# Attention probability transposes for even-layer heads 2 to 6: from TensorE to VectorE block transposes plus SBUF-to-SBUF DMAs, with the value product deferred one head and SBUF rebudgeted

A Trainium2 kernel in Tile, reviewed for correctness before it was run.

## The reference

~~~python
import jax
import jax.numpy as jnp
from jax import lax
import numpy as np
D_MODEL = 2048
BATCH = 1
SEQ = 512
DEPTH = 2
MIX_WIDTH = 2048
CONV_WIDTH = 1024
CONV_KERNEL = 31
MOBA_HEADS = 8
MOBA_HEAD_DIM = 128
MOBA_WIDTH = MOBA_HEADS * MOBA_HEAD_DIM
MOBA_BLOCK = 256
MOBA_TOPK = 3
MOBA_QCHUNK = 32
EVEN_IN = 3 * CONV_WIDTH + 4 * MOBA_WIDTH
DSA_HEADS = 16
DSA_HEAD_DIM = 128
DSA_WIDTH = DSA_HEADS * DSA_HEAD_DIM
Q_LORA = 512
KV_LORA = 256
IDX_HEADS = 16
IDX_DIM = 64
DSA_TOPK_MAX = 256
DSA_QCHUNK = 128
ODD_IN = Q_LORA + KV_LORA + IDX_DIM + IDX_HEADS + DSA_WIDTH
N_EVEN = (DEPTH + 1) // 2
N_ODD = DEPTH // 2
EPS = 1e-6
kernel_name = 'hybrid_conformer_moba_dsa_block'
def _rmsnorm(x, g):
    xf = x.astype(jnp.float32)
    y = xf * lax.rsqrt(jnp.mean(xf * xf, axis=-1, keepdims=True) + EPS)
    return (y * g.astype(jnp.float32)).astype(x.dtype)
def _layernorm(x, g, b):
    xf = x.astype(jnp.float32)
    mu = jnp.mean(xf, axis=-1, keepdims=True)
    xc = xf - mu
    y = xc * lax.rsqrt(jnp.mean(xc * xc, axis=-1, keepdims=True) + EPS)
    return (y * g.astype(jnp.float32) + b.astype(jnp.float32)).astype(x.dtype)
def _split_cols(z, sizes):
    out = []
    off = 0
    for s in sizes:
        out.append(z[..., off:off + s])
        off += s
    return out
def _conformer_conv(a_val, a_gt, w_dw, b_dw, ln_g, ln_b, w_pw, b_pw):
    u = a_val * jax.nn.sigmoid(a_gt)
    y = lax.conv_general_dilated(
        u, w_dw[:, None, :], window_strides=(1,), padding=[(CONV_KERNEL - 1, 0)],
        dimension_numbers=('NWC', 'WIO', 'NWC'), feature_group_count=CONV_WIDTH) + b_dw
    y = jax.nn.silu(_layernorm(y, ln_g, ln_b))
    return y @ w_pw + b_pw
def _moba_attention(q, k, v):
    b, t, h, dh = q.shape
    nb = -(-t // MOBA_BLOCK)
    pad = nb * MOBA_BLOCK - t
    q = q.transpose(0, 2, 1, 3)
    k = jnp.pad(k.transpose(0, 2, 1, 3), ((0, 0), (0, 0), (0, pad), (0, 0)))
    v = jnp.pad(v.transpose(0, 2, 1, 3), ((0, 0), (0, 0), (0, pad), (0, 0)))
    kb = k.reshape(b, h, nb, MOBA_BLOCK, dh)
    vb = v.reshape(b, h, nb, MOBA_BLOCK, dh)
    n_sel = min(MOBA_TOPK, nb - 1)
    scale = dh ** -0.5
    sel = None
    if n_sel > 0:
        k_mean = jnp.mean(kb, axis=3)
        gate = jnp.einsum('bhtd,bhnd->bhtn', q, k_mean)
        cur = jnp.arange(t) // MOBA_BLOCK
        fully_past = jnp.arange(nb)[None, :] < cur[:, None]
        gate = jnp.where(fully_past, gate, -jnp.inf)
        sel = lax.top_k(gate, n_sel)[1]
    bi = jnp.arange(b)[:, None, None, None]
    hi = jnp.arange(h)[None, :, None, None]
    def chunk(c):
        t0 = c * MOBA_QCHUNK
        blk = t0 // MOBA_BLOCK
        qc = lax.dynamic_slice_in_dim(q, t0, MOBA_QCHUNK, axis=2)
        k_own = lax.dynamic_index_in_dim(kb, blk, axis=2, keepdims=False)
        v_own = lax.dynamic_index_in_dim(vb, blk, axis=2, keepdims=False)
        qpos = t0 + jnp.arange(MOBA_QCHUNK)
        kpos = blk * MOBA_BLOCK + jnp.arange(MOBA_BLOCK)
        s_own = jnp.einsum('bhqd,bhsd->bhqs', qc, k_own) * scale
        s_own = jnp.where(kpos[None, :] <= qpos[:, None], s_own, -jnp.inf)
        if n_sel == 0:
            p = jax.nn.softmax(s_own.astype(jnp.float32), axis=-1).astype(v.dtype)
            return jnp.einsum('bhqs,bhsd->bhqd', p, v_own)
        sel_c = lax.dynamic_slice_in_dim(sel, t0, MOBA_QCHUNK, axis=2)
        k_sel = kb[bi, hi, sel_c]
        v_sel = vb[bi, hi, sel_c]
        s_past = jnp.einsum('bhqd,bhqksd->bhqks', qc, k_sel) * scale
        s_past = jnp.where((sel_c < blk)[..., None], s_past, -jnp.inf)
        logits = jnp.concatenate(
            [s_past.reshape(b, h, MOBA_QCHUNK, n_sel * MOBA_BLOCK), s_own], axis=-1)
        p = jax.nn.softmax(logits.astype(jnp.float32), axis=-1).astype(v.dtype)
        p_past = p[..., :n_sel * MOBA_BLOCK].reshape(b, h, MOBA_QCHUNK, n_sel, MOBA_BLOCK)
        p_own = p[..., n_sel * MOBA_BLOCK:]
        return (jnp.einsum('bhqks,bhqksd->bhqd', p_past, v_sel)
                + jnp.einsum('bhqs,bhsd->bhqd', p_own, v_own))
    out = lax.map(chunk, jnp.arange(t // MOBA_QCHUNK))
    return out.transpose(1, 0, 3, 2, 4).reshape(b, t, h * dh)
def _dsa_attention(q_lat, ckv, iq, ik, iw):
    b, t, h, c = q_lat.shape
    k_top = min(DSA_TOPK_MAX, t // 4)
    scale = DSA_HEAD_DIM ** -0.5
    bi = jnp.arange(b)[:, None, None]
    kpos = jnp.arange(t)
    def chunk(ci):
        t0 = ci * DSA_QCHUNK
        qpos = t0 + jnp.arange(DSA_QCHUNK)
        iq_c = lax.dynamic_slice_in_dim(iq, t0, DSA_QCHUNK, axis=1)
        iw_c = lax.dynamic_slice_in_dim(iw, t0, DSA_QCHUNK, axis=1)
        ql_c = lax.dynamic_slice_in_dim(q_lat, t0, DSA_QCHUNK, axis=1)
        idx = jnp.einsum('bqhd,bsd->bqhs', iq_c, ik)
        score = jnp.einsum('bqhs,bqh->bqs', jax.nn.relu(idx), iw_c)
        score = jnp.where(kpos[None, :] <= qpos[:, None], score, -jnp.inf)
        sel = lax.top_k(score, k_top)[1]
        kv = ckv[bi, sel]
        s = jnp.einsum('bqhc,bqkc->bqhk', ql_c, kv) * scale
        s = jnp.where((sel <= qpos[None, :, None])[:, :, None, :], s, -jnp.inf)
        p = jax.nn.softmax(s.astype(jnp.float32), axis=-1).astype(kv.dtype)
        return jnp.einsum('bqhk,bqkc->bqhc', p, kv)
    out = lax.map(chunk, jnp.arange(t // DSA_QCHUNK))
    return out.transpose(1, 0, 2, 3, 4).reshape(b, t, h, c)
def _even_layer(x, norm_g, w_in, b_glu, w_dw, b_dw, ln_g, ln_b, w_pw, b_pw, w_out):
    b, t, _ = x.shape
    z = _rmsnorm(x, norm_g) @ w_in
    a_val, a_gt, a_gate, q, k, v, b_gate = _split_cols(
        z, [CONV_WIDTH, CONV_WIDTH, CONV_WIDTH, MOBA_WIDTH, MOBA_WIDTH, MOBA_WIDTH, MOBA_WIDTH])
    ya = _conformer_conv(a_val + b_glu[:CONV_WIDTH], a_gt + b_glu[CONV_WIDTH:],
                         w_dw, b_dw, ln_g, ln_b, w_pw, b_pw) * jax.nn.silu(a_gate)
    shp = (b, t, MOBA_HEADS, MOBA_HEAD_DIM)
    yb = _moba_attention(q.reshape(shp), k.reshape(shp), v.reshape(shp)) * jax.nn.silu(b_gate)
    return jnp.concatenate([ya, yb], axis=-1) @ w_out
def _odd_layer(x, norm_g, w_in, q_norm, w_qb, kv_norm, w_uk, w_uv, w_iq, ik_g, ik_b, w_out):
    b, t, _ = x.shape
    z = _rmsnorm(x, norm_g) @ w_in
    cq, ckv, ik, iw, gate = _split_cols(z, [Q_LORA, KV_LORA, IDX_DIM, IDX_HEADS, DSA_WIDTH])
    cq = _rmsnorm(cq, q_norm)
    q = (cq @ w_qb).reshape(b, t, DSA_HEADS, DSA_HEAD_DIM)
    q_lat = jnp.einsum('bthd,hdc->bthc', q, w_uk)
    ckv = _rmsnorm(ckv, kv_norm)
    iq = (cq @ w_iq).reshape(b, t, IDX_HEADS, IDX_DIM)
    ik = _layernorm(ik, ik_g, ik_b)
    iw = iw * (IDX_HEADS ** -0.5 * IDX_DIM ** -0.5)
    o_lat = _dsa_attention(q_lat, ckv, iq, ik, iw)
    o = jnp.einsum('bthc,hcd->bthd', o_lat, w_uv).reshape(b, t, DSA_WIDTH)
    return (o * jax.nn.silu(gate)) @ w_out
def setup_inputs(seed: int = 0) -> dict:
    key = jax.random.key(seed)
    ks = jax.random.split(key, 24)
    f32 = jnp.float32
    out_mult = (2.0 * DEPTH) ** -0.5
    def w(k, shape, fan_in, mult=1.0):
        return jax.random.normal(k, shape, f32) * (mult * fan_in ** -0.5)
    def gain(k, shape):
        return 1.0 + 0.02 * jax.random.normal(k, shape, f32)
    def bias(k, shape):
        return 0.02 * jax.random.normal(k, shape, f32)
    return {
        'x': jax.random.normal(ks[0], (BATCH, SEQ, D_MODEL), f32),
        'even_norm': gain(ks[1], (N_EVEN, D_MODEL)),
        'even_w_in': w(ks[2], (N_EVEN, D_MODEL, EVEN_IN), D_MODEL),
        'even_b_glu': bias(ks[3], (N_EVEN, 2 * CONV_WIDTH)),
        'even_w_dw': w(ks[4], (N_EVEN, CONV_KERNEL, CONV_WIDTH), CONV_KERNEL),
        'even_b_dw': bias(ks[5], (N_EVEN, CONV_WIDTH)),
        'even_conv_ln_g': gain(ks[6], (N_EVEN, CONV_WIDTH)),
        'even_conv_ln_b': bias(ks[7], (N_EVEN, CONV_WIDTH)),
        'even_w_pw': w(ks[8], (N_EVEN, CONV_WIDTH, CONV_WIDTH), CONV_WIDTH),
        'even_b_pw': bias(ks[9], (N_EVEN, CONV_WIDTH)),
        'even_w_out': w(ks[10], (N_EVEN, MIX_WIDTH, D_MODEL), MIX_WIDTH, out_mult),
        'odd_norm': gain(ks[11], (N_ODD, D_MODEL)),
        'odd_w_in': w(ks[12], (N_ODD, D_MODEL, ODD_IN), D_MODEL),
        'odd_q_norm': gain(ks[13], (N_ODD, Q_LORA)),
        'odd_w_qb': w(ks[14], (N_ODD, Q_LORA, DSA_WIDTH), Q_LORA),
        'odd_kv_norm': gain(ks[15], (N_ODD, KV_LORA)),
        'odd_w_uk': w(ks[16], (N_ODD, DSA_HEADS, DSA_HEAD_DIM, KV_LORA), DSA_HEAD_DIM),
        'odd_w_uv': w(ks[17], (N_ODD, DSA_HEADS, KV_LORA, DSA_HEAD_DIM), KV_LORA),
        'odd_w_iq': w(ks[18], (N_ODD, Q_LORA, IDX_HEADS * IDX_DIM), Q_LORA),
        'odd_ik_ln_g': gain(ks[19], (N_ODD, IDX_DIM)),
        'odd_ik_ln_b': bias(ks[20], (N_ODD, IDX_DIM)),
        'odd_w_out': w(ks[21], (N_ODD, DSA_WIDTH, D_MODEL), DSA_WIDTH, out_mult),
        'final_norm': gain(ks[22], (D_MODEL,)),
    }
def reference(x, even_norm, even_w_in, even_b_glu, even_w_dw, even_b_dw, even_conv_ln_g,
              even_conv_ln_b, even_w_pw, even_b_pw, even_w_out, odd_norm, odd_w_in, odd_q_norm,
              odd_w_qb, odd_kv_norm, odd_w_uk, odd_w_uv, odd_w_iq, odd_ik_ln_g, odd_ik_ln_b,
              odd_w_out, final_norm):
    for layer in range(DEPTH):
        i = layer // 2
        if layer % 2 == 0:
            x = x + _even_layer(x, even_norm[i], even_w_in[i], even_b_glu[i], even_w_dw[i],
                                even_b_dw[i], even_conv_ln_g[i], even_conv_ln_b[i],
                                even_w_pw[i], even_b_pw[i], even_w_out[i])
        else:
            x = x + _odd_layer(x, odd_norm[i], odd_w_in[i], odd_q_norm[i], odd_w_qb[i],
                               odd_kv_norm[i], odd_w_uk[i], odd_w_uv[i], odd_w_iq[i],
                               odd_ik_ln_g[i], odd_ik_ln_b[i], odd_w_out[i])
    return _rmsnorm(x, final_norm)
_drawn_inputs = setup_inputs
def setup_inputs(seed=0):
    import zlib
    import numpy as np
    out = dict(_drawn_inputs(seed))
    spreads = {}
    factors = {'even_norm': 8.0,
     'even_b_glu': 8.0,
     'even_b_dw': 8.0,
     'even_conv_ln_g': 8.0,
     'even_conv_ln_b': 8.0,
     'even_b_pw': 8.0,
     'odd_norm': 6.607,
     'odd_q_norm': 8.0,
     'odd_kv_norm': 8.0,
     'odd_ik_ln_g': 8.0,
     'odd_ik_ln_b': 8.0,
     'final_norm': 2.824}
    for name, (base, spread) in spreads.items():
        noise = np.random.default_rng([zlib.crc32(name.encode()), seed]).standard_normal(out[name].shape)
        drawn = base * np.exp(spread * noise) if base else spread * noise
        out[name] = jnp.asarray(drawn.astype(out[name].dtype))
    for name, factor in factors.items():
        out[name] = (out[name] * factor).astype(out[name].dtype)
    return out
~~~

## The kernel before

This version passed the check below.

~~~python
from contextlib import ExitStack
import concourse.bass as bass
import concourse.tile as tile
from concourse import mybir
F32 = mybir.dt.float32
F32R = mybir.dt.float32r
I32 = mybir.dt.int32
AF = mybir.ActivationFunctionType
OP = mybir.AluOpType
PSUM = bass.MemoryType.PSUM
DRAM = bass.MemoryType.DRAM
P = 128
T = 512
NT = T // P
DM = 2048
KC = DM // P
CW = 1024
NCW = CW // P
TAPS = 31
HE = 8
HO = 16
HI = 16
DI = 64
KTOP = 128
TKP = 4.0
GI = 4
PIECE = 512
EPS = 1e-6
SCALE = 128.0 ** -0.5
IWS = 1.0 / 32.0
BIG = 3.0e38
OUT = -3.4e38
CUT = -3.3e38
def f32(ap):
    return ap.bitcast(F32)
class Builder:
    def __init__(self, tc, ctx, d, out):
        self.tc = tc
        self.nc = tc.nc
        self.d = d
        self.out = out
        self.t = 30.0
        p = lambda name, **k: ctx.enter_context(tc.tile_pool(name=name, bufs=1, **k))
        self.sb = p("sb")
        self.ps = p("ps", space=PSUM)
        self.dr = p("dr", space=DRAM)
        self.n = 0
        self.marks = []
    def at(self, t):
        self.tc.cur_priority = int(1000 * max(t, 1.0))
    def name(self, s):
        self.n += 1
        return f"{s}_{self.n}"
    BUFS = dict(A1=16, A2=16, G=8, Y=16, T=8, C=8, tmp=4, p=2, wr=4, wh=3, wl=3, u=4, pt=8, row=2, col=24, m8=6)
    def s(self, tag, shape=(P, T), dt=F32):
        return self.sb.tile(list(shape), dt, tag=tag, name=self.name(tag), bufs=self.BUFS[tag])
    PB = dict(g=2, s=2, x=3, o=1)
    def psum(self, tag):
        return self.ps.tile([P, 512], F32, tag="ps" + tag, name=self.name("ps" + tag), bufs=self.PB[tag])
    def const(self, name, shape, dt=F32):
        return self.sb.tile(list(shape), dt, tag="k_" + name, name=name, bufs=1)
    def mm3(self, ps, lh, ll, rh, rl, start, stop, first=False):
        mm = self.nc.tensor.matmul
        if first:
            mm(ps, lh, rh, start=start, stop=False)
            mm(ps, lh, rl, start=False, stop=False)
            return mm(ps, ll, rh, start=False, stop=stop)
        i = mm(ps, lh, rl, start=start, stop=False)
        mm(ps, ll, rh, start=False, stop=False)
        mm(ps, lh, rh, start=False, stop=stop)
        return i
    def split(self, src, th, tl, scale=None):
        nc = self.nc
        if scale is None:
            i = nc.scalar.activation(th, src, AF.Copy)
            nc.vector.tensor_tensor(tl, src, f32(th), op=OP.subtract)
        else:
            i = nc.scalar.activation(th, src, AF.Copy, scale=scale)
            nc.vector.scalar_tensor_tensor(tl, src, scale, f32(th), op0=OP.mult, op1=OP.subtract)
        return getattr(i, "ins", i)
    LEAD = 8.0
    def weights(self, dram, t, tags=("wr", "wh", "wl"), queue=None):
        n = dram.shape[-1]
        self.at(t - self.LEAD)
        raw = self.s(tags[0], (P, PIECE))
        wh = self.s(tags[1], (P, PIECE), F32R)
        wl = self.s(tags[2], (P, PIECE), F32R)
        (queue or self.nc.sync).dma_start(raw[:, :n], dram)
        self.split(raw[:, :n], wh[:, :n], wl[:, :n])
        return wh, wl
    STEP = 0.65
    def gemm(self, dram, xs, m=P, tag="g", n=T):
        nk = len(xs)
        ps = self.psum(tag)
        t0 = self.t
        per = PIECE // P
        cuts = list(range(0, nk, per)) + [nk]
        for k0, k1 in zip(cuts, cuts[1:]):
            nkk = k1 - k0
            wh, wl = self.weights(dram[:, k0 * m:(k0 + nkk) * m], t0 + self.STEP * k0)
            for k in range(nkk):
                self.at(t0 + self.STEP * (k0 + k))
                xh, xl = xs[k0 + k]
                i = self.mm3(ps[:m, :n], wh[:, k * m:(k + 1) * m], wl[:, k * m:(k + 1) * m], xh, xl,
                         k0 + k == 0, k0 + k == nk - 1)
                if k0 + k == 0:
                    self.marks.append((i.ins.name, t0))
        self.t = t0 + self.STEP * nk
        self.at(self.t)
        return ps
    XSTEP = 2.0
    def gemm_three(self, drams):
        ps = [self.psum(t) for t in "gsx"]
        t0 = self.t
        cuts = (0, 1, 2, 4, 8, 12, 16)
        for k0, k1 in zip(cuts, cuts[1:]):
            w = [self.weights(dram[:, k0 * P:k1 * P], t0 + self.XSTEP * k0 if k0 else 9.5, ("C", "T", "pt"),
                              self.nc.scalar if k0 == 0 and i else None) for i, dram in enumerate(drams)]
            for k in range(k0, k1):
                self.at(t0 + self.XSTEP * k)
                xh, xl = self.xs[k]
                for i, (wh, wl) in enumerate(w):
                    ws = slice((k - k0) * P, (k - k0 + 1) * P)
                    self.mm3(ps[i], wh[:, ws], wl[:, ws], xh, xl, k == 0, k == KC - 1, first=k < 2)
        self.t = t0 + 33
        return ps
    def colsum(self, src, rows=P, m=P, at=lambda o: None, tag="u"):
        sh, sl = self.s(tag, dt=F32R)[:rows], self.s(tag, dt=F32R)[:rows]
        self.split(src[:rows], sh, sl)
        at(2)
        ps = self.psum("o")
        for i, a in enumerate((sl, sh)):
            self.nc.tensor.matmul(ps[:m, :], self.one[:rows, :m], a, start=i == 0, stop=i == 1)
        return ps[:m, :]
    def rms(self, dst, sq, n, rows=P, t=None, gap=1.0):
        nc = self.nc
        at = (lambda o: None) if t is None else (lambda o: self.at(t + gap * o))
        at(0)
        ps = self.colsum(sq, rows, rows, at)
        at(4)
        v, y = self.s("u")[:rows, :T], self.s("u")[:rows, :T]
        dst = dst[:rows]
        nc.vector.tensor_scalar(v, ps, 1.0 / n, EPS, op0=OP.mult, op1=OP.add)
        nc.scalar.activation(y, v, AF.Abs_reciprocal_sqrt)
        nc.vector.tensor_tensor(dst, y, y, op=OP.mult)
        nc.vector.scalar_tensor_tensor(dst, dst, -0.5, v, op0=OP.mult, op1=OP.mult)
        nc.vector.scalar_tensor_tensor(dst, dst, 1.5, y, op0=OP.add, op1=OP.mult)
        return None if t is None else t + 11
    def inv_rms(self, dst, sq, n, rows=P, t=None, cs=range(NT), gap=1.0, col=None):
        nc = self.nc
        at = (lambda o: None) if t is None else (lambda o: self.at(t + gap * o))
        at(0)
        sq = sq if isinstance(sq, list) else [sq]
        m = len(cs)
        ps = self.psum("o")
        for i, c in enumerate(cs):
            for j, a in enumerate(sq):
                nc.tensor.matmul(ps[:, i:i + 1], a[:rows, c * P:(c + 1) * P], self.ones[:rows, 0:1],
                                 start=j == 0, stop=j == len(sq) - 1)
        at(2)
        v, y = [self.s("m8", (P, 8))[:, :m] for _ in range(2)]
        r = self.s("m8", (P, 8))[:, :m] if col is None else col
        nc.vector.tensor_scalar(v, ps[:, :m], 1.0 / n, EPS, op0=OP.mult, op1=OP.add)
        nc.scalar.activation(y, v, AF.Sqrt)
        nc.vector.reciprocal(y, y)
        nc.vector.tensor_tensor(r, y, y, op=OP.mult)
        nc.vector.scalar_tensor_tensor(r, r, -0.5, v, op0=OP.mult, op1=OP.mult)
        nc.vector.scalar_tensor_tensor(r, r, 1.5, y, op0=OP.add, op1=OP.mult)
        dg = self.s("u")
        at(6)
        for i in range(m):
            nc.vector.tensor_scalar(dg[:, i * P:(i + 1) * P], self.ident, r[:, i:i + 1], None, op0=OP.mult)
        at(9)
        ps = self.psum("o")
        nc.tensor.matmul(ps[:, :m * P], self.ones, dg[:, :m * P], start=True, stop=True)
        if dst is None:
            return ps
        nc.scalar.activation(dst, ps, AF.Copy)
        return None if t is None else t + 11
    def attention(self, q, k, v, bias, ts, tt, tv, ptag="p"):
        nc = self.nc
        px = []
        for c in range(NT):
            w = P * (c + 1)
            self.at(ts(c))
            ps = self.psum("s")
            cs = slice(c * P, (c + 1) * P)
            self.mm3(ps[:, :w], q[0][:, cs], q[1][:, cs], k[0][:, :w], k[1][:, :w], True, True)
            p = self.s(ptag)
            mn, sm = self.s("col", (P, 1)), self.s("col", (P, 1))
            nc.vector.tensor_tensor_reduce(out=p[:, :w], in0=ps[:, :w], in1=bias(c), scale=1.0, scalar=-OUT,
                                           op0=OP.add, op1=OP.min, accum_out=mn)
            nc.scalar.activation(p[:, :w], p[:, :w], AF.Exp, bias=mn, scale=-1.0, accum_out=sm)
            nc.vector.reciprocal(sm, sm)
            nc.vector.tensor_scalar(p[:, :w], p[:, :w], sm, None, op0=OP.mult)
            self.at(tt(c))
            if c == 0:
                px = [self.psum("x") for _ in range(3)]
            for j in range(c + 1):
                b, o = BLOCK[j]
                o += (c - j) * P
                nc.tensor.transpose(px[b][:, o:o + P], p[:, j * P:(j + 1) * P], self.ident)
        parts = []
        for b in (0, 1):
            ph, pl = self.s("pt", dt=F32R), self.s("pt", dt=F32R)
            self.split(px[b], ph, pl)
            parts.append((ph, pl))
        hl = self.s("pt", dt=F32R)
        self.split(px[2][:, :256], hl[:, :256], hl[:, 256:])
        parts.append((hl[:, :256], hl[:, 256:]))
        self.at(tv)
        po = self.psum("o")
        for j in range(NT):
            b, o = BLOCK[j]
            vh, vl = v(j)
            n = T - j * P
            self.mm3(po[:, j * P:], vh, vl, parts[b][0][:, o:o + n], parts[b][1][:, o:o + n], j == 0, j == NT - 1)
        return po
    def setup(self):
        nc, d = self.nc, self.d
        self.at(0)
        idle = self.s("u", dt=F32R)
        nc.vector.memset(f32(idle), 0.0)
        warm = self.s("m8", (P, 8))
        nc.scalar.activation(warm, f32(idle[:, :8]), AF.Copy)
        ps = self.psum("o")
        for i in range(7):
            nc.tensor.matmul(ps, idle[:, :P], idle, start=True, stop=True)
        jp = self.s("tmp", (P, P), I32)
        nc.gpsimd.iota(jp, pattern=[[1, P]], base=0, channel_multiplier=-1)
        self.ident = self.const("ident", (P, P))
        nc.vector.tensor_scalar(self.ident, jp, 0.0, None, op0=OP.is_equal)
        self.cmask = self.const("cmask", (P, T))
        nc.vector.memset(self.cmask, 0.0)
        nc.vector.tensor_scalar(self.cmask[:, T - P:], jp, 0.0, BIG, op0=OP.is_gt, op1=OP.mult)
        self.ones = self.const("ones", (P, P))
        nc.vector.memset(self.ones, 1.0)
        self.one = self.const("one", (P, P), F32R)
        nc.scalar.activation(self.one, self.ones, AF.Copy)
        self.zero_pad = None
        self.cst = self.const("cst", (P, d["cst"].shape[-1]))
        self.xg = self.const("xg", (P, KC))
        self.at(0.5)
        nc.scalar.dma_start(self.xg, d["xg"])
        self.at(30)
        nc.sync.dma_start(self.cst, d["cst"])
        self.r = self.const("r", (P, T))
        self.rcol = self.const("rcol", (P, NT))
    def c(self, key, i=0, rows=P):
        o = COLS[key] + i
        return self.cst[:rows, o:o + 1]
    def load_x(self):
        nc, d = self.nc, self.d
        self.xs = []
        raw = []
        acc = self.s("row")
        for k in range(KC):
            self.at(12 + self.XSTEP * k if k else 1)
            x = self.s("Y")
            nc.sync.dma_start(x, d["xT"][:, k, :])
            tag = "A1" if k < 8 else "A2"
            xh, xl = self.s(tag, dt=F32R), self.s(tag, dt=F32R)
            last = self.split(x, xh, xl, self.xg[:, k:k + 1])
            self.xs.append((xh, xl))
            raw.append(x)
        with self.tc.issue_after(last):
            for k in range(KC):
                self.at(40 + 0.6 * k)
                sq = acc if k == 0 else self.s("tmp")
                nc.scalar.activation(sq, raw[k], AF.Square)
                if k:
                    nc.vector.tensor_tensor(acc, acc, sq, op=OP.add)
        self.inv_rms(self.r, acc, DM, t=54, col=self.rcol)
        self.at(self.t)
    def conv_in(self):
        nc, d = self.nc, self.d
        self.cy, self.ag = [], []
        self.t = 20.0
        for n in range(NCW):
            if n == 0:
                pg, pv, pa = self.gemm_three([d["w_in"][m * NCW] for m in (1, 0, 2)])
                self.at(self.t)
            else:
                pg = self.gemm(d["w_in"][NCW + n], self.xs, tag="x" if n == 1 else "g")
            sg = self.s("tmp")
            nc.vector.tensor_tensor(sg, pg, self.r, op=OP.mult)
            nc.scalar.activation(sg, sg, AF.Sigmoid, bias=self.c("b_glu", NCW + n))
            if n:
                pv = self.gemm(d["w_in"][n], self.xs, tag="x" if n == 1 else "g")
            va = self.s("tmp")
            nc.vector.tensor_tensor(va, pv, self.r, op=OP.mult)
            u = self.s("u", (P, TAPS - 1 + T))
            nc.vector.memset(u[:, :TAPS - 1], 0.0)
            nc.vector.scalar_tensor_tensor(u[:, TAPS - 1:], va, self.c("b_glu", n), sg, op0=OP.add, op1=OP.mult)
            if n:
                pa = self.gemm(d["w_in"][2 * NCW + n], self.xs)
            g = self.s("G")
            nc.vector.tensor_tensor(g, pa, self.r, op=OP.mult)
            nc.scalar.activation(g, g, AF.Silu)
            keep = self.dr.tile([P, T], F32, tag=f"ag_{n}", name=f"ag_{n}", bufs=1)
            nc.sync.dma_start(keep, g)
            self.ag.append(keep)
            y = self.s("C")
            for i in range(TAPS):
                self.at(self.t + 10 + 1.6 * i)
                if i == 0:
                    nc.vector.tensor_scalar(y, u[:, :T], self.c("w_dw", n * TAPS), self.c("b_dw", n),
                                            op0=OP.mult, op1=OP.add)
                else:
                    nc.vector.scalar_tensor_tensor(y, u[:, i:i + T], self.c("w_dw", n * TAPS + i), y,
                                                   op0=OP.mult, op1=OP.add)
            self.cy.append(y)
    def conv_norm(self):
        nc = self.nc
        def step():
            nonlocal t
            t += 1.6
            self.at(t)
        t = self.t
        acc = self.s("row")
        for n in range(1, NCW):
            step()
            nc.vector.tensor_tensor(acc, self.cy[0] if n == 1 else acc, self.cy[n], op=OP.add)
        mu = self.s("row")
        t += 2
        self.at(t)
        nc.scalar.activation(mu, self.colsum(acc), AF.Copy, scale=1.0 / CW)
        yield
        t = self.t
        for n in range(NCW):
            step()
            nc.vector.tensor_tensor(self.cy[n], self.cy[n], mu, op=OP.subtract)
        acc = self.s("row")
        for n in range(NCW):
            self.at(t - 8 + n)
            sq = self.s("u") if n else acc
            nc.scalar.activation(sq, self.cy[n], AF.Square)
            if n:
                step()
                nc.vector.tensor_tensor(acc, acc, sq, op=OP.add)
        rs = self.s("row")
        self.rms(rs, acc, CW, t=t)
        yield
        t = self.t
        for n in range(NCW):
            step()
            nc.vector.tensor_tensor(self.cy[n], self.cy[n], rs, op=OP.mult)
        for n in range(NCW):
            self.at(t + 0.1 * n + n // 4 * 8)
            nc.scalar.activation(self.cy[n], self.cy[n], AF.Silu, scale=self.c("ln_g", n), bias=self.c("ln_b", n))
        yield
    def values(self, g, tags=("gg", "xx")):
        out = []
        for b in range(2):
            t0 = self.t
            ps = [self.psum(tag) for tag in tags[b]]
            for k in range(KC):
                wh, wl = self.weights(self.d["w_v"][g, k], t0 + 1.3 * k)
                self.at(t0 + 1.3 * k)
                xh, xl = self.xs[k]
                for i in range(2):
                    cs = slice((2 * b + i) * P, (2 * b + i + 1) * P)
                    self.mm3(ps[i], xh[:, cs], xl[:, cs], wh, wl, k == 0, k == KC - 1)
            self.t = t0 + 1.3 * KC
            self.at(self.t)
            for i in range(2):
                j = 2 * b + i
                vh, vl = self.s("G", dt=F32R), self.s("G", dt=F32R)
                self.split(ps[i], vh, vl, self.rcol[:, j:j + 1])
                out.append((vh, vl))
        return out
    def heads_qk(self, h):
        nc, parts = self.nc, []
        for w in range(2):
            ps = self.gemm(self.d["w_in"][(3 + w) * NCW + h], self.xs)
            z = self.s("tmp")
            if w == 0:
                nc.vector.scalar_tensor_tensor(z, ps, -SCALE, self.r, op0=OP.mult, op1=OP.mult)
            else:
                nc.vector.tensor_tensor(z, ps, self.r, op=OP.mult)
            zh, zl = self.s("T", dt=F32R), self.s("T", dt=F32R)
            self.split(z, zh, zl)
            parts.append((zh, zl))
        return parts
    def even(self):
        nc, d = self.nc, self.d
        self.conv_in()
        self.ys = [None] * KC
        qk = [self.heads_qk(h) for h in range(2)]
        for h in range(HE):
            if h > 1:
                qk.append(self.heads_qk(h))
            if h % 4 == 0:
                v = self.values(h // 4)
            th = self.t - 20.8
            q, k = qk[h]
            hs = slice(h % 4 * P, (h % 4 + 1) * P)
            po = self.attention(q, k, lambda j: (v[j][0][:, hs], v[j][1][:, hs]),
                                lambda c: self.cmask[:, T - P * (c + 1):],
                                lambda c: th + 23 + 1.3 * c, lambda c: th + 32 + 1.3 * c, th + 42)
            ps = self.gemm(d["w_in"][5 * NCW + h], self.xs)
            g = self.s("T")
            nc.vector.tensor_tensor(g, ps, self.r, op=OP.mult)
            nc.scalar.activation(g, g, AF.Silu)
            y = self.s("tmp")
            nc.vector.tensor_tensor(y, po, g, op=OP.mult)
            yh, yl = self.s("Y", dt=F32R), self.s("Y", dt=F32R)
            self.split(y, yh, yl)
            self.ys[NCW + h] = (yh, yl)
            self.t += 5.3
            if h == 1:
                norm = self.conv_norm()
            if 1 <= h <= 3:
                next(norm)
                self.at(self.t)
        self.at(self.t - 13)
        cs = []
        for n in range(NCW):
            ch, cl = self.s("A1" if n < 4 else "A2", dt=F32R), self.s("A1" if n < 4 else "A2", dt=F32R)
            self.split(self.cy[n], ch, cl)
            cs.append((ch, cl))
        for n in range(NCW):
            self.at(self.t - 10)
            y = self.s("u")
            nc.sync.dma_start(y, self.ag[n])
            ps = self.gemm(d["w_pw"][n], cs)
            nc.vector.scalar_tensor_tensor(y, ps, self.c("b_pw", n), y, op0=OP.add, op1=OP.mult)
            yh, yl = self.s("G", dt=F32R), self.s("T", dt=F32R)
            self.split(y, yh, yl)
            self.ys[n] = (yh, yl)
        ys = self.ys[NCW:] + self.ys[:NCW]
        self.x1 = []
        self.xs = []
        acc = self.s("row")
        for n in range(KC):
            self.at(self.t - 10)
            x = self.s("tmp")
            nc.sync.dma_start(x, d["xT"][:, n, :])
            ps = self.gemm(d["w_out"][n], ys)
            nc.vector.tensor_tensor(x, x, ps, op=OP.add)
            tag = "A1" if n < 8 else "A2"
            xh, xl = self.s(tag, dt=F32R), self.s(tag, dt=F32R)
            self.split(x, xh, xl, self.c("odd_norm", n))
            self.xs.append((xh, xl))
            keep = self.dr.tile([P, T], F32, tag=f"x1_{n}", name=f"x1_{n}", bufs=1)
            nc.sync.dma_start(keep, x)
            self.x1.append(keep)
            if n == 0:
                nc.scalar.activation(acc, x, AF.Square)
            else:
                sq = self.s("u")
                nc.scalar.activation(sq, x, AF.Square)
                nc.vector.tensor_tensor(acc, acc, sq, op=OP.add)
        self.rms(self.r, acc, DM)
    def normed(self, zs, n, key, tag):
        nc = self.nc
        acc = self.s("row")
        for i, z in enumerate(zs):
            if i == 0:
                nc.scalar.activation(acc, z, AF.Square)
            else:
                sq = self.s("u")
                nc.scalar.activation(sq, z, AF.Square)
                nc.vector.tensor_tensor(acc, acc, sq, op=OP.add)
        rs = self.s("row")
        self.rms(rs, acc, n)
        parts = []
        for i, z in enumerate(zs):
            nc.vector.scalar_tensor_tensor(z, z, self.c(key, i), rs, op0=OP.mult, op1=OP.mult)
            zh, zl = self.s(tag, dt=F32R), self.s(tag, dt=F32R)
            self.split(z, zh, zl)
            parts.append((zh, zl))
        return parts
    def scaled(self, n, tag):
        ps = self.gemm(self.d["w_in2"][n], self.xs)
        z = self.s(tag)
        self.nc.vector.tensor_tensor(z, ps, self.r, op=OP.mult)
        return z
    def odd(self):
        nc, d = self.nc, self.d
        cq = self.normed([self.scaled(n, "C") for n in range(4)], 512, "q_norm", "G")
        ckv = self.normed([self.scaled(4 + n, "C") for n in range(2)], 256, "kv_norm", "T")
        m = DI + HI
        ps = self.gemm(d["w_ikw"], self.xs, m=m)
        z = self.s("C")
        nc.vector.tensor_tensor(z[:m, :], ps[:m, :], self.r[:m, :], op=OP.mult)
        iw = self.const("iw", (P, NT, HI))
        px = self.psum("x")
        for c in range(NT):
            nc.tensor.transpose(px[:, c * P:c * P + m], z[:m, c * P:(c + 1) * P], self.ident[:m, :m])
            nc.vector.tensor_scalar(iw[:, c, :], px[:, c * P + DI:c * P + m], IWS, None, op0=OP.mult)
        ik = self.s("C")
        mu = self.colsum(z[:DI, :], DI, DI)
        nc.vector.scalar_tensor_tensor(ik[:DI, :], mu, -1.0 / DI, z[:DI, :], op0=OP.mult, op1=OP.add)
        sq = self.s("u")
        nc.scalar.activation(sq[:DI, :], ik[:DI, :], AF.Square)
        rs = self.s("row")
        self.rms(rs, sq, DI, DI)
        nc.vector.scalar_tensor_tensor(ik[:DI, :], ik[:DI, :], self.c("ik_g", 0, DI), rs[:DI, :],
                                       op0=OP.mult, op1=OP.mult)
        nc.vector.tensor_scalar(ik[:DI, :], ik[:DI, :], self.c("ik_b", 0, DI), None, op0=OP.add)
        nc.sync.dma_start(ik[DI:, :], ik[:DI, :])
        lo, hi = slice(0, DI), slice(DI, P)
        ilh, ihl = self.s("T", dt=F32R), self.s("T", dt=F32R)
        nc.scalar.activation(ihl[lo, :], ik[lo, :], AF.Copy)
        nc.scalar.activation(ilh[hi, :], ik[hi, :], AF.Copy)
        nc.vector.tensor_tensor(ilh[lo, :], ik[lo, :], f32(ihl[lo, :]), op=OP.subtract)
        nc.vector.tensor_tensor(ihl[hi, :], ik[hi, :], f32(ilh[hi, :]), op=OP.subtract)
        h0, zh = self.s("T", dt=F32R), self.s("T", dt=F32R)
        nc.vector.memset(f32(h0[hi, :]), 0.0)
        nc.vector.memset(f32(zh[lo, :]), 0.0)
        nc.scalar.activation(h0[lo, :], ik[lo, :], AF.Copy)
        nc.scalar.activation(zh[hi, :], ik[hi, :], AF.Copy)
        gates = []
        def gate():
            n = len(gates)
            ps = self.gemm(d["w_in2"][6 + n], self.xs)
            g = self.s("Y")
            nc.vector.tensor_tensor(g, ps, self.r, op=OP.mult)
            nc.scalar.activation(g, g, AF.Silu)
            gates.append(g)
        for _ in range(3):
            gate()
        sc = {c: self.s("C") for c in range(1, NT)}
        for i in range(HI // 2):
            ps = self.gemm(d["w_iq"][i], [(a[:, KTOP:], b[:, KTOP:]) for a, b in cq], n=T - KTOP)
            for e in range(2):
                h = 2 * i + e
                own, other = (lo, hi) if e == 0 else (hi, lo)
                iq = self.s("C", dt=F32R)
                n = T - KTOP
                nc.scalar.activation(iq[own, :n], ps[own, :n], AF.Copy)
                nc.vector.tensor_tensor(iq[other, :n], ps[own, :n], f32(iq[own, :n]), op=OP.subtract)
                cross, main = (ilh, h0) if e == 0 else (ihl, zh)
                for c in range(1, NT):
                    w = P * (c + 1)
                    cs = slice(c * P - KTOP, (c + 1) * P - KTOP)
                    px = self.psum("s" if (3 * h + c) % 5 < 2 else "x")
                    nc.tensor.matmul(px[:, :w], iq[:, cs], cross[:, :w], start=True, stop=False)
                    nc.tensor.matmul(px[:, :w], iq[:, cs], main[:, :w], start=False, stop=True)
                    rl = self.s("tmp" if (3 * h + c) % 2 else "u")
                    nc.scalar.activation(rl[:, :w], px[:, :w], AF.Relu)
                    if h == 0:
                        nc.vector.tensor_scalar(sc[c][:, :w], rl[:, :w], iw[:, c, h:h + 1], None, op0=OP.mult)
                    else:
                        nc.vector.scalar_tensor_tensor(sc[c][:, :w], rl[:, :w], iw[:, c, h:h + 1], sc[c][:, :w],
                                                       op0=OP.mult, op1=OP.add)
            self.t += 2
            if i < GI:
                gate()
        tk = self.t + 2
        for c in range(1, NT):
            self.at(tk)
            a = sc[c][:, :P * (c + 1)]
            nc.vector.tensor_tensor(a, a, self.cmask[:, T - P * (c + 1):], op=OP.subtract)
        for r in range(KTOP // 8):
            self.at(tk)
            tk += TKP
            m8 = [self.s("m8", (P, 8)) for _ in range(1, NT)]
            for c in range(1, NT):
                nc.vector.max(m8[c - 1], sc[c][:, :P * (c + 1)])
            for c in range(1, NT):
                a = sc[c][:, :P * (c + 1)]
                nc.vector.match_replace(out=a, in_to_replace=m8[c - 1], in_values=a, imm_value=OUT)
        for c in range(1, NT):
            a = sc[c][:, :P * (c + 1)]
            nc.vector.tensor_scalar(a, a, CUT, BIG, op0=OP.is_gt, op1=OP.mult)
        while len(gates) < HO:
            gate()
        def bias(c):
            return self.cmask[:, T - P:] if c == 0 else sc[c][:, :P * (c + 1)]
        self.ys = []
        D = 9.9
        for pair in range(HO // 2):
            t0 = self.t
            wv, wk, wq0, wq1 = [self.weights(d["w_qk"][pair, :, 512 * i:512 * (i + 1)], t0 + (0, 2.6, 3.9, 12.5)[i])
                                for i in range(4)]
            self.at(t0)
            v = []
            for b in range(2):
                ps = self.psum("g")
                for a in range(2):
                    c = 2 * b + a
                    for k in range(2):
                        cs = slice(c * P, (c + 1) * P)
                        ws = slice(256 * k, 256 * (k + 1))
                        self.mm3(ps[:, 256 * a:256 * (a + 1)], ckv[k][0][:, cs], ckv[k][1][:, cs],
                                 wv[0][:, ws], wv[1][:, ws], k == 0, k == 1)
                vh, vl = self.s("A2", dt=F32R), self.s("A2", dt=F32R)
                self.split(ps, vh, vl)
                v.append((vh, vl))
            for e in range(2):
                h = 2 * pair + e
                th = t0 + D * e + (0 if e else 2.6)
                parts = []
                for i, (w, xs, o) in enumerate(((wk, ckv, 256 * e), ((wq0, wq1)[e], cq, 0))):
                    self.at(th + 1.3 * i)
                    ps = self.psum("g")
                    for k in range(len(xs)):
                        ws = slice(o + P * k, o + P * (k + 1))
                        self.mm3(ps, w[0][:, ws], w[1][:, ws], xs[k][0], xs[k][1], k == 0, k == len(xs) - 1)
                    zh, zl = self.s("A2", dt=F32R), self.s("A2", dt=F32R)
                    if i:
                        nc.scalar.activation(zh, ps, AF.Copy, scale=-SCALE)
                        nc.vector.scalar_tensor_tensor(zl, ps, -SCALE, f32(zh), op0=OP.mult, op1=OP.subtract)
                    else:
                        self.split(ps, zh, zl)
                    parts.append((zh, zl))
                k, q = parts
                def vj(j):
                    o = 256 * (j % 2) + P * e
                    return v[j // 2][0][:, o:o + P], v[j // 2][1][:, o:o + P]
                po = self.attention(q, k, vj, bias, lambda c: th + 6.5 + 1.2 * c, lambda c: th + 12 + 1.2 * c, th + 19, "C")
                y = self.s("tmp")
                nc.vector.tensor_tensor(y, po, gates[h], op=OP.mult)
                yh, yl = self.s("Y", dt=F32R), self.s("A1", dt=F32R)
                self.split(y, yh, yl)
                self.ys.append((yh, yl))
            self.t = t0 + 2 * D
    def final(self):
        nc, d = self.nc, self.d
        late = 3
        x2, x1 = [], []
        acc = self.s("row")
        lasts = []
        def take(n, x, ps, hs):
            nc.vector.tensor_tensor(x[:, hs], x[:, hs], ps, op=OP.add)
            sq = self.s("u") if n else acc
            nc.scalar.activation(sq[:, hs], x[:, hs], AF.Square)
            if n == KC - 1:
                lasts.append(sq)
            elif n:
                nc.vector.tensor_tensor(acc[:, hs], acc[:, hs], sq[:, hs], op=OP.add)
            nc.scalar.activation(x2[n][:, hs], x[:, hs], AF.Copy, scale=self.c("final_norm", n))
        for n in range(KC):
            self.at(self.t - 10)
            x = self.s("tmp")
            nc.sync.dma_start(x, self.x1[n])
            x1.append(x)
            x2.append(self.s("G" if n < 8 else "C"))
            if n < KC - late:
                take(n, x, self.gemm(d["w_out2"][n], self.ys), slice(0, T))
        ws = []
        for i in range(late):
            for k0 in range(0, KC, PIECE // P):
                n = KC - late + i
                ws.append(self.weights(d["w_out2"][n, :, k0 * P:k0 * P + PIECE],
                                       self.t + 5.2 * i + 0.325 * k0, ("wr",) + (("A2", "A2") if i < 2 else ("T", "T"))))
        warm = self.s("m8", (P, 8))
        nc.scalar.activation(warm, acc[:, :8], AF.Sqrt)
        H = T // 2
        for half in range(2):
            hs = slice(half * H, (half + 1) * H)
            for i in range(late):
                n = KC - late + i
                ps = self.psum("g")
                for k in range(KC):
                    self.at(self.t + 0.325 * k)
                    wh, wl = ws[i * 4 + k // 4]
                    o = slice(k % 4 * P, (k % 4 + 1) * P)
                    yh, yl = self.ys[k]
                    self.mm3(ps[:, :H], wh[:, o], wl[:, o], yh[:, hs], yl[:, hs], k == 0, k == KC - 1)
                self.t += 5.2
                self.at(self.t)
                take(n, x1[n], ps[:, :H], hs)
            r = self.inv_rms(None, [acc, lasts[half]], DM, t=None if half else self.t + 2, gap=0.5,
                             cs=range(half * NT // 2, (half + 1) * NT // 2))
            for n in range(0, KC, 2):
                o = self.s(("wr", "wh", "wl")[n // 2 % 3], (P, PIECE))
                for i in range(2):
                    nc.vector.tensor_tensor(o[:, i * H:(i + 1) * H], x2[n + i][:, hs], r[:, :H], op=OP.mult)
                nc.sync.dma_start(self.out[:, n:n + 2, hs], o.rearrange("p (n t) -> p n t", t=H))
BLOCK = ((0, 0), (1, 0), (2, 0), (1, 384))
COLS = {}
TCKW = dict(schedule_with_timeline_sim=True)
def _columns():
    o = 0
    for key, n in (("b_glu", 2 * NCW), ("b_dw", NCW), ("w_dw", NCW * TAPS), ("ln_g", NCW),
                   ("ln_b", NCW), ("b_pw", NCW), ("odd_norm", KC), ("q_norm", 4), ("kv_norm", 2),
                   ("final_norm", KC), ("ik_g", 1), ("ik_b", 1)):
        COLS[key] = o
        o += n
    return o
NCOLS = _columns()
def body(tc, d, out):
    with ExitStack() as ctx:
        b = Builder(tc, ctx, d, out)
        b.setup()
        b.load_x()
        b.even()
        b.odd()
        b.final()
    return b
def layout(inputs):
    import numpy as np
    I = {k: np.asarray(v) for k, v in inputs.items()}
    cont = np.ascontiguousarray
    def tiles(w):
        k, n = w.shape
        return cont(w.reshape(k // P, P, n // P, P).transpose(2, 1, 0, 3)).reshape(n // P, P, k)
    a = {}
    a["xT"] = cont(I["x"][0].T.reshape(KC, P, T).transpose(1, 0, 2))
    wi = I["even_w_in"][0]
    a["w_in"] = tiles(np.concatenate([wi[:, :5 * CW], wi[:, 6 * CW:]], axis=1))
    a["w_v"] = cont(wi[:, 5 * CW:6 * CW].reshape(KC, P, 2, PIECE).transpose(2, 0, 1, 3))
    a["w_pw"] = tiles(I["even_w_pw"][0])
    wo = I["even_w_out"][0]
    a["w_out"] = tiles(np.concatenate([wo[CW:], wo[:CW]], axis=0))
    w2 = I["odd_w_in"][0]
    a["w_in2"] = tiles(np.concatenate([w2[:, :768], w2[:, 848:]], axis=1))
    a["w_ikw"] = cont(w2[:, 768:848].reshape(KC, P, 80).transpose(1, 0, 2)).reshape(P, KC * 80)
    a["w_iq"] = tiles(I["odd_w_iq"][0])
    qb = tiles(I["odd_w_qb"][0]).reshape(HO // 2, 2, P, 512).transpose(0, 2, 1, 3).reshape(HO // 2, P, 1024)
    uk = I["odd_w_uk"][0].reshape(HO // 2, 2, P, 2, P).transpose(0, 4, 1, 3, 2).reshape(HO // 2, P, 512)
    uv = I["odd_w_uv"][0].reshape(HO // 2, 2, 2, P, P).transpose(0, 3, 2, 1, 4).reshape(HO // 2, P, 512)
    a["w_qk"] = cont(np.concatenate([uv, uk, qb], axis=2))
    a["w_out2"] = tiles(I["odd_w_out"][0])
    col = lambda v: v.reshape(-1, P).T
    a["xg"] = cont(col(I["even_norm"][0]))
    pad = lambda v: np.concatenate([v, v]).reshape(P, 1)
    a["cst"] = cont(np.concatenate([
        col(I["even_b_glu"][0]), col(I["even_b_dw"][0]),
        I["even_w_dw"][0].reshape(TAPS, NCW, P).transpose(2, 1, 0).reshape(P, NCW * TAPS),
        col(I["even_conv_ln_g"][0]), col(I["even_conv_ln_b"][0]), col(I["even_b_pw"][0]), col(I["odd_norm"][0]),
        col(I["odd_q_norm"][0]), col(I["odd_kv_norm"][0]), col(I["final_norm"]),
        pad(I["odd_ik_ln_g"][0]), pad(I["odd_ik_ln_b"][0])], axis=1))
    return a
def kernel(**inputs):
    import numpy as np
    import concourse.bacc as bacc
    from concourse.bass_utils import run_bass_kernel_spmd
    arrays = {f"in_{k}": v for k, v in layout(inputs).items()}
    nc = bacc.Bacc("TRN2", target_bir_lowering=False, num_devices=1, dynamic_dma_scratch_size=8192)
    d = {k[3:]: nc.dram_tensor(k, v.shape, mybir.dt.from_np(v.dtype), kind="ExternalInput").ap()
         for k, v in arrays.items()}
    out = nc.dram_tensor("outT", (P, KC, T), F32, kind="ExternalOutput").ap()
    with tile.TileContext(nc, **TCKW) as tc:
        body(tc, d, out)
    r = run_bass_kernel_spmd(nc, [arrays], core_ids=[0])
    o = r.results[0]["outT"]
    return np.ascontiguousarray(o.transpose(2, 1, 0)).reshape(1, T, DM)
~~~

## The change

For the MoBA heads in `TURNED`, the change takes the probability transposes off TensorE. VectorE transposes 32x32 blocks into a staging tile, and sixteen GpSimd-queue DMAs move the blocks to their final partitions. The value product of such a head runs one head later, behind the next head's Q and K projections, so that the DMA latency is hidden. The `p` tag, one `pt` buffer and most of the DMA scratch are given up to pay for the two 8 KiB staging tiles.

~~~diff
--- before.py
+++ after.py
@@ -27,8 +27,9 @@
 PIECE = 512
 EPS = 1e-6
 SCALE = 128.0 ** -0.5
 IWS = 1.0 / 32.0
+TURNED = range(2, 7)
 BIG = 3.0e38
 OUT = -3.4e38
 CUT = -3.3e38
 def f32(ap):
@@ -50,9 +51,9 @@
         self.tc.cur_priority = int(1000 * max(t, 1.0))
     def name(self, s):
         self.n += 1
         return f"{s}_{self.n}"
-    BUFS = dict(A1=16, A2=16, G=8, Y=16, T=8, C=8, tmp=4, p=2, wr=4, wh=3, wl=3, u=4, pt=8, row=2, col=24, m8=6)
+    BUFS = dict(A1=16, A2=16, G=8, Y=16, T=8, C=8, tmp=4, wr=4, wh=3, wl=3, u=4, pt=7, row=2, col=24, m8=6)
     def s(self, tag, shape=(P, T), dt=F32):
         return self.sb.tile(list(shape), dt, tag=tag, name=self.name(tag), bufs=self.BUFS[tag])
     PB = dict(g=2, s=2, x=3, o=1)
     def psum(self, tag):
@@ -102,8 +103,10 @@
                 self.at(t0 + self.STEP * (k0 + k))
                 xh, xl = xs[k0 + k]
                 i = self.mm3(ps[:m, :n], wh[:, k * m:(k + 1) * m], wl[:, k * m:(k + 1) * m], xh, xl,
                          k0 + k == 0, k0 + k == nk - 1)
+                if k0 + k == 15:
+                    self.mid = i.ins.name
                 if k0 + k == 0:
                     self.marks.append((i.ins.name, t0))
         self.t = t0 + self.STEP * nk
         self.at(self.t)
@@ -176,9 +179,9 @@
         if dst is None:
             return ps
         nc.scalar.activation(dst, ps, AF.Copy)
         return None if t is None else t + 11
-    def attention(self, q, k, v, bias, ts, tt, tv, ptag="p"):
+    def attention(self, q, k, v, bias, ts, tt, tv, ptag="u"):
         nc = self.nc
         px = []
         for c in range(NT):
             w = P * (c + 1)
@@ -215,8 +218,48 @@
             vh, vl = v(j)
             n = T - j * P
             self.mm3(po[:, j * P:], vh, vl, parts[b][0][:, o:o + n], parts[b][1][:, o:o + n], j == 0, j == NT - 1)
         return po
+    def turned(self, q, k, bias, ts):
+        nc = self.nc
+        z, y = self.turn
+        for c in range(NT):
+            w = P * (c + 1)
+            self.at(ts(c))
+            ps = self.psum("s")
+            cs = slice(c * P, (c + 1) * P)
+            self.mm3(ps[:, :w], q[0][:, cs], q[1][:, cs], k[0][:, :w], k[1][:, :w], True, True)
+            p = self.s("u")
+            mn, sm = self.s("col", (P, 1)), self.s("col", (P, 1))
+            nc.vector.tensor_tensor_reduce(out=p[:, :w], in0=ps[:, :w], in1=bias(c), scale=1.0, scalar=-OUT,
+                                           op0=OP.add, op1=OP.min, accum_out=mn)
+            nc.scalar.activation(p[:, :w], p[:, :w], AF.Exp, bias=mn, scale=-1.0, accum_out=sm)
+            nc.vector.reciprocal(sm, sm)
+            nc.vector.tensor_scalar(p[:, :w], p[:, :w], sm, None, op0=OP.mult)
+            nc.vector.transpose(z[:, :, c, :c + 1, :], p[:, :w].rearrange("p (j b x) -> p b j x", b=4, x=32))
+        for a in range(4):
+            for b in range(4):
+                nc.gpsimd.dma_start(y[32 * b:32 * (b + 1), a], z[32 * a:32 * (a + 1), b])
+    def turned_values(self, v, tv, behind):
+        y = self.turn[1]
+        self.at(tv - 2)
+        tiles = [self.s("pt", dt=F32R) for _ in range(5)]
+        parts = [(tiles[0], tiles[1]), (tiles[2], tiles[3]), (tiles[4][:, :256], tiles[4][:, 256:])]
+        for j in range(NT):
+            b, o = BLOCK[j]
+            n = T - j * P
+            src = y[:, :, j:, j, :].rearrange("p a c i -> p c a i")
+            i = self.split(src, *[x[:, o:o + n].rearrange("p (c a i) -> p c a i", a=4, i=32) for x in parts[b]])
+            if j == 0:
+                self.tc.add_manual_dep(i, behind, mybir.DependencyInfo(mybir.DependencyClass.Sync, mybir.DependencyReason.DATA))
+        self.at(tv)
+        po = self.psum("o")
+        for j in range(NT):
+            b, o = BLOCK[j]
+            vh, vl = v(j)
+            self.mm3(po[:, j * P:], vh, vl, parts[b][0][:, o:o + T - j * P], parts[b][1][:, o:o + T - j * P],
+                     j == 0, j == NT - 1)
+        return po
     def setup(self):
         nc, d = self.nc, self.d
         self.at(0)
         idle = self.s("u", dt=F32R)
@@ -244,8 +287,12 @@
         nc.scalar.dma_start(self.xg, d["xg"])
         self.at(30)
         nc.sync.dma_start(self.cst, d["cst"])
         self.r = self.const("r", (P, T))
+        self.turn = [self.const("turn%d" % i, (P, 4 * T)).rearrange("p (b c j i) -> p b c j i", b=4, c=4, j=4)
+                     for i in range(2)]
+        self.at(60)
+        nc.vector.memset(self.turn[0], 0.0)
         self.rcol = self.const("rcol", (P, NT))
     def c(self, key, i=0, rows=P):
         o = COLS[key] + i
         return self.cst[:rows, o:o + 1]
@@ -381,33 +428,46 @@
             zh, zl = self.s("T", dt=F32R), self.s("T", dt=F32R)
             self.split(z, zh, zl)
             parts.append((zh, zl))
         return parts
+    def gate(self, h, po, g):
+        y = self.s("tmp")
+        self.nc.vector.tensor_tensor(y, po, g, op=OP.mult)
+        yh, yl = self.s("Y", dt=F32R), self.s("Y", dt=F32R)
+        self.split(y, yh, yl)
+        self.ys[NCW + h] = (yh, yl)
     def even(self):
         nc, d = self.nc, self.d
         self.conv_in()
         self.ys = [None] * KC
         qk = [self.heads_qk(h) for h in range(2)]
+        late = None
         for h in range(HE):
             if h > 1:
                 qk.append(self.heads_qk(h))
+            if late:
+                t = self.t
+                po = self.turned_values(late[0], t + 0, self.mid)
+                self.gate(h - 1, po, late[1])
+                self.at(t)
             if h % 4 == 0:
                 v = self.values(h // 4)
             th = self.t - 20.8
             q, k = qk[h]
-            hs = slice(h % 4 * P, (h % 4 + 1) * P)
-            po = self.attention(q, k, lambda j: (v[j][0][:, hs], v[j][1][:, hs]),
-                                lambda c: self.cmask[:, T - P * (c + 1):],
-                                lambda c: th + 23 + 1.3 * c, lambda c: th + 32 + 1.3 * c, th + 42)
+            bias = lambda c: self.cmask[:, T - P * (c + 1):]
+            heads = lambda v, h: lambda j: [x[:, h % 4 * P:(h % 4 + 1) * P] for x in v[j]]
+            if h in TURNED:
+                self.turned(q, k, bias, lambda c: th + 23 + 1.3 * c)
+            else:
+                po = self.attention(q, k, heads(v, h), bias, lambda c: th + 23 + 1.3 * c,
+                                    lambda c: th + 32 + 1.3 * c, th + 42)
             ps = self.gemm(d["w_in"][5 * NCW + h], self.xs)
             g = self.s("T")
             nc.vector.tensor_tensor(g, ps, self.r, op=OP.mult)
             nc.scalar.activation(g, g, AF.Silu)
-            y = self.s("tmp")
-            nc.vector.tensor_tensor(y, po, g, op=OP.mult)
-            yh, yl = self.s("Y", dt=F32R), self.s("Y", dt=F32R)
-            self.split(y, yh, yl)
-            self.ys[NCW + h] = (yh, yl)
+            if h not in TURNED:
+                self.gate(h, po, g)
+            late = (heads(v, h), g) if h in TURNED else None
             self.t += 5.3
             if h == 1:
                 norm = self.conv_norm()
             if 1 <= h <= 3:
@@ -729,9 +789,9 @@
     import numpy as np
     import concourse.bacc as bacc
     from concourse.bass_utils import run_bass_kernel_spmd
     arrays = {f"in_{k}": v for k, v in layout(inputs).items()}
-    nc = bacc.Bacc("TRN2", target_bir_lowering=False, num_devices=1, dynamic_dma_scratch_size=8192)
+    nc = bacc.Bacc("TRN2", target_bir_lowering=False, num_devices=1, dynamic_dma_scratch_size=1024)
     d = {k[3:]: nc.dram_tensor(k, v.shape, mybir.dt.from_np(v.dtype), kind="ExternalInput").ap()
          for k, v in arrays.items()}
     out = nc.dram_tensor("outT", (P, KC, T), F32, kind="ExternalOutput").ap()
     with tile.TileContext(nc, **TCKW) as tc:
~~~

## The check

The check is the build for the chip, then a run in the instruction-level simulator with its race detector on. The run must end, and the outputs must be finite and agree with the reference within bounds. The ways it can end:

A. it passes
B. a data race: two accesses to the same memory (SBUF, PSUM or DRAM) that nothing orders, a PSUM bank conflict among them
C. a semaphore race: a wait that different increments can meet, or an increment or clear that is not ordered with a wait and can change what the wait sees
D. deadlock or hang: instructions wait on each other for ever, whether the build finds the cycle, the simulator stops, or the run times out
E. NaN or inf turns up in an output or on the way
F. wrong values: finite, but they differ from the reference by more than the check allows
G. a read of memory that was never written or still holds another tile's data, or an access out of bounds
H. the build refuses the kernel: no space, an operand or instruction that the hardware rules do not allow, or a check of the builder such as low-precision accumulation
I. the chip stops the program with an error

## The review, before the run

**Index algebra.** The Trainium skill's page "VectorE: DVE Perf Modes" says a VectorE transpose works on independent 32x32 blocks.
- Both operands of `nc.vector.transpose` have shape `[128, 4, c+1, 32]` and stream in (b, j, x) order. So `z[32a+x, b, c, j, i]` holds p_c[query 32a+i, key 128j+32b+x].
- `y[32 * b:32 * (b + 1), a]` taken from `z[32 * a:32 * (a + 1), b]` puts key 32b+x on the partition and keeps (a, c, j, i) free.
- `y[:, :, j:, j, :].rearrange("p a c i -> p c a i")` yields queries in order 128(c-j)+32a+i. That is the column order `attention` builds with `o += (c - j) * P`.
- Widths 512, 384, 256 and 128 land at `BLOCK` offsets 0, 0, 0 and 384. This is correct, and the data is only moved, so numerics do not change.

**Uninitialised data.** The DMAs read every (c, j) of `z`, while the transposes write only j <= c. `nc.vector.memset(self.turn[0], 0.0)` covers the rest, and nothing dirties it later. The sixteen DMAs cover all of `y`, and only j <= c is read from it.

**Staging reuse.** `z` and `y` are single tiles shared by five heads.
- In code order, `turned_values` for head h-1 reads `y` before `turned` for head h rewrites `z` and issues the next DMAs. The scheduler sees these as ordinary read and write hazards on tracked tiles.
- Two DMAs of one head never write the same bytes of `y`.

**Slots.** In this kernel a slot deadlock needs a tile that is used at or after the point where its slot's next owner is first written in code.
- `T` (8): g2 is tile 15, and its last use is after tile 19; its slot is next claimed by tile 23. g3 is tile 20, used after 24 and reclaimed at 28. Later heads keep this spacing.
- `G` (8): `values(1)` overwrites all eight value tiles. Head 3's deferred product is traced before `if h % 4 == 0`, and `heads(v, h)` binds the old list.
- `u` (4): each `p` dies inside its own c iteration. The most `u` tiles alive together in `rms` is three.
- `pt` (7): five per head, and three per cut in `gemm_three`.
- PSUM `o` (1): `po` is consumed by `gate` before any other `o` is taken. PSUM `s` is used and freed per c.

**Deferred bookkeeping.** `late` is set for h = 2 to 6 and consumed at h = 3 to 7 with `self.gate(h - 1, ...)`. Head 7 is not turned, so nothing remains after the loop, and all `ys` entries are filled.

**Manual edge.** `add_manual_dep(i, behind, ...)` makes a ScalarE split wait for the k = 15 matmul of the K projection just traced. That matmul is earlier in code, so no cycle arises. The `Sync` class suits a cross-engine edge. Omitting `reason` is a small API risk.

**SBUF budget.** There are 95 tiles of 2048 B, or 194560 B.
- `u` adds 8704 B, and `col` and `m8` add 960 B.
- The older constants and `iw` add 7328 B, and `turn` adds 16384 B.
- The total is 227936 B with 32-byte padding. The limit is about 228,200 B, which leaves about 250 B. It fits, but barely.

**DMA scratch.** This deserves the least trust. These are the kernel's first GpSimd-queue DMAs, and the scratch falls to 1024 B.
- Each DMA moves 32 contiguous rows of 2048 B, provided the (c, j, i) dims merge.
- The Trainium skill's page "DMA: Bandwidth & Descriptors" places each ring on 16 partitions and gives 16-byte descriptors, so 64 entries per partition.
- Spread over 16 engines, a DMA needs 2 data entries and a completion entry per engine. Sixteen DMAs need 48, which fits.
- Without merging, 128-byte runs would give 512 descriptors per DMA, or 32 plus one per engine. A single DMA would still fit, but the queue would be tight.

**Operand shapes.** The transpose and the splits have at most three free dims. The memset has four, all contiguous. The DMAs are fp32 to fp32, so there is no cast. fp32r outputs keep the existing split pattern.

No suspicion stays open except builder limits on the new instructions and the scratch ring.

A 0.70, B 0.06, C 0.02, D 0.05, E 0.01, F 0.05, G 0.02, H 0.08, I 0.01.

Forecast: A

## The result

The version passed the check.

## An earlier try

An earlier version of this change deadlocked:

~~~text
DeadlockException: Deadlock detected!
Tile A1_1256_5907 (needed by I-5909, InstActivation from kernel.py::76) is waiting for a slot of tag 'A1' of pool 'sb' (bufs=16); all of that tag's slots are held by A1_10_104, A1_11_105, A1_13_110, A1_14_111, A1_16_116, A1_17_117, A1_19_122, A1_20_123, A1_22_128, A1_23_129, A1_25_134, A1_26_135, A1_28_140, A1_29_141, A1_7_98, A1_8_99.
Tile A2_1264_5923 (needed by I-5925, InstActivation from kernel.py::76) is waiting for a slot of tag 'A2' of pool 'sb' (bufs=16); all of that tag's slots are held by A2_31_146, A2_32_147, A2_34_152, A2_35_153, A2_37_158, A2_38_159, A2_40_164, A2_41_165, A2_43_170, A2_44_171, A2_46_176, A2_47_177, A2_49_182, A2_50_183, A2_52_188, A2_53_189.
Tile G_934_4512 (needed by I-4514, InstActivation from kernel.py::79) is waiting for a slot of tag 'G' of pool 'sb' (bufs=8); all of that tag's slots are held by G_558_2917, G_559_2918, G_560_2921, G_561_2922, G_612_3119, G_613_3120, G_614_3123, G_615_3124.
Tile psg_1008_4786 (needed by I-4793, InstMatmult from kernel.py::69) is waiting for a slot of tag 'psg' of pool 'ps' (bufs=2); all of that tag's slots are held by psg_884_4318, psg_885_4319.
[cut]
~~~

From that version to this one:

~~~diff
--- before.py
+++ after.py
@@ -104,7 +104,7 @@
                 xh, xl = xs[k0 + k]
                 i = self.mm3(ps[:m, :n], wh[:, k * m:(k + 1) * m], wl[:, k * m:(k + 1) * m], xh, xl,
                          k0 + k == 0, k0 + k == nk - 1)
-                if k0 + k == 6:
+                if k0 + k == 15:
                     self.mid = i.ins.name
                 if k0 + k == 0:
                     self.marks.append((i.ins.name, t0))
@@ -444,6 +444,11 @@
         for h in range(HE):
             if h > 1:
                 qk.append(self.heads_qk(h))
+            if late:
+                t = self.t
+                po = self.turned_values(late[0], t + 0, self.mid)
+                self.gate(h - 1, po, late[1])
+                self.at(t)
             if h % 4 == 0:
                 v = self.values(h // 4)
             th = self.t - 20.8
@@ -459,16 +464,9 @@
             g = self.s("T")
             nc.vector.tensor_tensor(g, ps, self.r, op=OP.mult)
             nc.scalar.activation(g, g, AF.Silu)
-            if late:
-                t = self.t
-                po0 = self.turned_values(late[0], t - 3, self.mid)
-                self.gate(h - 1, po0, late[1])
-                self.at(t)
-            if h in TURNED:
-                late = heads(v, h), g
-            else:
-                late = None
+            if h not in TURNED:
                 self.gate(h, po, g)
+            late = (heads(v, h), g) if h in TURNED else None
             self.t += 5.3
             if h == 1:
                 norm = self.conv_norm()
~~~

## Why

**The risk is the place of the deferred value product in the head loop.** The earlier try decides this. Its log, which is cut, and the code together give a ring once the name counter is followed.

- `values` draws two PSUM names, then 16 × 3 weight names, then four `G` names per batch. The holders `G_558` to `G_561` and `G_612` to `G_615` have 50 other names between them, so they are the eight tiles of `values(0)`.
- `psg_884` and `psg_885` plus 48 weight names lead to `G_934`. These are the first PSUM pair and the first value tile of `values(1)`.
- The second batch ends at name 991. `turned` for head 4 takes four names in each of four trips, 992 to 1007. `psg_1008` is therefore head 4's gate projection.

In the earlier code the order was: `values(0)`, `values(1)`, head 4's gate projection, then head 3's product. The waits run in a ring:
1. `G_934` waits for a slot held by `values(0)`, which head 3's product still had to read.
2. That product's first split waits, through `add_manual_dep`, for the k = 6 matmul of the last traced gemm, which is head 4's gate projection.
3. That gemm waits for a `psg` slot.
4. Both `psg` slots belong to `values(1)`, whose evacuation needs `G_934`.

The `A1` and `A2` entries are later: they want the slots of `self.xs`, which the stalled projections still read.

**What the passing version does.** `po = self.turned_values(late[0], t + 0, self.mid)` now precedes `if h % 4 == 0:`. Head 3's last use of `values(0)` is traced before any `values(1)` tile. `self.mid` is now a matmul of head 4's K projection, which needs nothing from `values(1)`. Changing 6 to 15 alone would have left the ring, since that matmul writes the same `psg_1008` (not run).

**The move also puts `y` in the right order.** `y` is one tile for all heads. Now head h-1's `src = y[:, :, j:, j, :]` is traced before head h's DMAs rewrite it, so the tracked write-after-read hazard protects it. In the earlier order the read followed `turned(h)` for h = 3 to 6, so it would have taken head h's probabilities. The build stopped first, so this was not run.

**Head 7's accumulator.** PSUM tag `o` has one buffer. `gate` for head 6 now reads its `po` before `attention` for head 7 takes the slot. The earlier order took a second `o` tile while head 7's `po` was still unread. That reads as another ring through `tmp` order, but it was not run.

**Layout.** `z` holds key 32b+x on partition x of query block a. The DMA `y[32 * b:32 * (b + 1), a]` puts that key on its own partition. The read order (c, a, i) matches the `BLOCK` offsets. Swapping a and b on one side would have permuted keys and queries. `memset(self.turn[0], 0.0)` fills the blocks j > c that the DMAs copy, and the splits never read them.

**Space.** The review's sum is 227936 B against about 228,200 B. One more 2048 B tile, or a scratch of 8192 B, would not fit by that sum (not run).

**Not settled.** No run shows whether the move alone was enough, or whether the manual edge was needed to close the ring. No run shows how full the 1024 B scratch gets.

## On a chip

The sixteen GpSimd-queue DMAs per turned head share a descriptor scratch of 1024 B, and the pass does not show how that ring behaves on a chip. The Trainium skill's page "Debugging Trainium Hangs" lists too many descriptors for the Pool queue's SBUF carveout as a cause of hangs; the review's count is 48 of 64 entries if the rows merge, and no run here measured it.

## The review in hindsight

The forecast was right. The deciding step was "Head 3's deferred product is traced before `if h % 4 == 0`, and `heads(v, h)` binds the old list." The earlier try deadlocked on those eight `G` slots when the product came after `values(1)`.

"`turned_values` for head h-1 reads `y` before `turned` for head h rewrites `z`" and "`po` is consumed by `gate` before any other `o` is taken" were also sound closures. The move gave both.

One reason is too weak. "That matmul is earlier in code, so no cycle arises" would have cleared the earlier try as well: there the gate projection's matmul also stood before the split, yet the manual edge is part of the ring as read from the log and the code. What had to be checked is whether the matmul can get its PSUM slot without anything that waits for the split. Head 4's K projection does not wait for the `psg` tiles of `values(1)`, because it is traced before `values(1)` takes them.

The scratch ring was named as least trusted, and the pass gave no sign of trouble there.

## What to carry to other kernels

When a consumer is deferred to a later trip, list every tile it still reads and find the first later code that takes a slot of the same tag; if the tag has no spare buffers and the consumer stands after that code, check that nothing the consumer waits for is held up behind that code. For a manual dependency, being earlier in code is not enough: follow the source instruction to the slots it needs, and check that none is held up by the instruction that waits on it. A single staging tile shared across trips needs the same look, since moving its reader past its next writer changes which trip's data is read.
